# A change to a kernel

A Trainium2 kernel in Tile for eight cores. Each change is traced through the code before it is run; then its result is given, and at the end why.

## The inputs

From the reference program:

~~~python
D_MODEL = 1024
BATCH = 1
SEQ = 256
DEPTH = 1
DEC_BATCH = 1
DEC_SEQ = 1024
PAST_LEN = 128
N_ATTN_HEADS = 8
N_KV_HEADS = 2
ATTN_HEAD_DIM = 64
WINDOW = 128
ATTN_BLOCK = 128
ROPE_THETA = 10000.0
N_GLA_HEADS = 4
GLA_KEY_DIM = 64
GLA_VALUE_DIM = 128
GLA_GATE_RANK = 16
GLA_GATE_NORMALIZER = 16.0
GLA_CHUNK = 64
D_FF = 2816
EPS = 1e-6
ATTN_Q = N_ATTN_HEADS * ATTN_HEAD_DIM
ATTN_KV = N_KV_HEADS * ATTN_HEAD_DIM
GLA_QK = N_GLA_HEADS * GLA_KEY_DIM
GLA_V = N_GLA_HEADS * GLA_VALUE_DIM
MIX_WIDTH = ATTN_Q + GLA_V
IN_SPLIT_OFFSETS = [ATTN_Q, ATTN_Q + ATTN_KV, ATTN_Q + 2 * ATTN_KV, ATTN_Q + 2 * ATTN_KV + GLA_QK, ATTN_Q + 2 * ATTN_KV + 2 * GLA_QK, ATTN_Q + 2 * ATTN_KV + 2 * GLA_QK + GLA_V, ATTN_Q + 2 * ATTN_KV + 2 * GLA_QK + 2 * GLA_V, ATTN_Q + 2 * ATTN_KV + 2 * GLA_QK + 2 * GLA_V + GLA_GATE_RANK]
IN_PROJ_WIDTH = ATTN_Q + 2 * ATTN_KV + 2 * GLA_QK + 2 * GLA_V + 2 * GLA_GATE_RANK
kernel_name = 'hymba_swa_gla_macaron_encoder'
def setup_float32(seed: int = 0) -> dict:
    key = jax.random.key(0)
    ks = jax.random.split(key, 24)
    f32 = jnp.float32
    def w(k, shape, fan_in):
        return jax.random.normal(k, shape, f32) * (fan_in ** -0.5)
    def gain(k, shape):
        return 1.0 + 0.01 * jax.random.normal(k, shape, f32)
    return {
        'x_prompt': jax.random.normal(ks[0], (BATCH, SEQ, D_MODEL), f32),
        'x_sample': jax.random.normal(ks[1], (DEC_BATCH, DEC_SEQ, D_MODEL), f32),
        'norm_ffn1': gain(ks[2], (DEPTH, D_MODEL)),
        'w_ffn1_gate': w(ks[3], (DEPTH, D_MODEL, D_FF), D_MODEL),
        'w_ffn1_up': w(ks[4], (DEPTH, D_MODEL, D_FF), D_MODEL),
        'w_ffn1_down': w(ks[5], (DEPTH, D_FF, D_MODEL), D_FF),
        'norm_mix': gain(ks[6], (DEPTH, D_MODEL)),
        'w_in': w(ks[7], (DEPTH, D_MODEL, IN_PROJ_WIDTH), D_MODEL),
        'attn_sink': 0.5 * jax.random.normal(ks[8], (DEPTH, N_ATTN_HEADS), f32),
        'w_gla_decay_fwd': w(ks[9], (DEPTH, GLA_GATE_RANK, GLA_QK), GLA_GATE_RANK),
        'b_gla_decay_fwd': 0.1 * jax.random.normal(ks[10], (DEPTH, GLA_QK), f32),
        'w_gla_decay_bwd': w(ks[11], (DEPTH, GLA_GATE_RANK, GLA_QK), GLA_GATE_RANK),
        'b_gla_decay_bwd': 0.1 * jax.random.normal(ks[12], (DEPTH, GLA_QK), f32),
        'gla_out_norm': gain(ks[13], (DEPTH, GLA_VALUE_DIM)),
        'w_out': w(ks[14], (DEPTH, MIX_WIDTH, D_MODEL), MIX_WIDTH),
        'norm_ffn2': gain(ks[15], (DEPTH, D_MODEL)),
        'w_ffn2_gate': w(ks[16], (DEPTH, D_MODEL, D_FF), D_MODEL),
        'w_ffn2_up': w(ks[17], (DEPTH, D_MODEL, D_FF), D_MODEL),
        'w_ffn2_down': w(ks[18], (DEPTH, D_FF, D_MODEL), D_FF),
        'norm_final': gain(ks[19], (D_MODEL,)),
    }
def setup_float32(seed=0):
    import zlib
    import numpy as np
    out = dict(_drawn_inputs(seed))
    spreads = {}
    factors = {'norm_ffn1': 8.0,
     'norm_mix': 6.739,
     'attn_sink': 8.0,
     'b_gla_decay_fwd': 4.622,
     'b_gla_decay_bwd': 4.784,
     'gla_out_norm': 8.0,
     'norm_ffn2': 8.0,
     'norm_final': 5.676}
    for name, (base, spread) in spreads.items():
        noise = np.random.default_rng([zlib.crc32(name.encode()), seed]).standard_normal(out[name].shape)
        drawn = base * np.exp(spread * noise) if base else spread * noise
        out[name] = __import__('jax').numpy.asarray(drawn.astype(out[name].dtype))
    for name, factor in factors.items():
        out[name] = (out[name] * factor).astype(out[name].dtype)
    return out
def setup_inputs():
    return {k: jnp.asarray(v).astype(jnp.bfloat16) for k, v in setup_float32(0).items()}
~~~

## The kernel

This version passes the check below. Parts that the changes do not touch are left out, as marked.

~~~python
from contextlib import ExitStack
import numpy as np
import ml_dtypes
from concourse import bass, mybir
from concourse.libnrt import (
    PhysicalAddress,
    get_dma_mask_from_physical,
    logical_to_physical_core_id,
)
BF = mybir.dt.bfloat16
F32 = mybir.dt.float32
I32 = mybir.dt.int32
AF = mybir.ActivationFunctionType
OP = mybir.AluOpType
PE = mybir.EngineType.PE
ACT = mybir.EngineType.Activation
SP = mybir.EngineType.SP
POOL = mybir.EngineType.Pool
NT = 320
ARMS = 128
EPS = 1e-6
SUBS = ((128, 192), (0, 128))
BLK = ((0, 128), (128, 128), (256, 64))
# ... lines 24 to 95 left out
NWARM = 24
def kernel(tc, ins, outs):
    nc = tc.nc
    V, S, G, T, D = nc.vector, nc.scalar, nc.gpsimd, nc.tensor, nc.sync
    tabs = {k: nc.inline_tensor(a, name="tab_" + k) for k, a in _tables().items()}
    pid = D.partition_id()
    par = pid % 2
    def arm_peer(arm, lg):
        pp = logical_to_physical_core_id(lg, arm.node_id_4, trn_type="TRN2")
        pa = PhysicalAddress.from_phys(pp)
        mask = get_dma_mask_from_physical(arm.pa.phys, pp)
        return dict(pid=pa.pnc, routing_id=pa.rid, dma_engine_mask=mask)
    def incs(arm, src, dst):
        a = logical_to_physical_core_id(src, arm.node_id_4, trn_type="TRN2")
        b = logical_to_physical_core_id(dst, arm.node_id_4, trn_type="TRN2")
        return bin(get_dma_mask_from_physical(a, b)).count("1")
    with ExitStack() as es:
        sb = es.enter_context(tc.sbuf_pool(name="sb", bufs=1))
# ... lines 114 to 116 left out
        def bank(name, dt=F32):
            return pb.tile([128, 512 if dt == F32 else 1024], dt, name=name, tag="b")
        def dbank(name):
            return pg.tile([128, 2, 512], F32, name=name, tag="gu")
# ... lines 121 to 123 left out
        def st(shape, dt, name, tag=None, til=None):
            a, b = ph[0], ph[0] if til is None else til
            size = int(np.prod(shape[1:])) * (4 if dt == F32 else 2)
            size = -(-size // 32) * 32
            if tag in tags:
                off = tags[tag]
            else:
                off = 0
                for o, e in sorted((o, e) for o, e, x, y in placed if x <= b and a <= y):
                    if off + size <= o:
                        break
                    off = max(off, e)
                if tag:
                    tags[tag] = off
            placed.append((off, off + size, a, b))
            return sb.tile(shape, dt, name=name, tag=name, offset=off)
        def wt(shape, dt, name, tag):
            return wk.tile(shape, dt, name=name, tag=tag)
        last_mm = [None]
        def keep(t, n):
            for i in range(n):
                T.matmul(t[:, 1, 320:512], lhsT=ones[:], rhs=xm[:, i % 8, 0:192], start=True, stop=True)
        def mm(out, lhsT, rhs, start, stop):
            last_mm[0] = T.matmul(out, lhsT=lhsT, rhs=rhs, start=start, stop=stop)
        def bc(ap, n):
            return ap.unsqueeze(1).to_broadcast([ap.shape[0], n, ap.shape[1]])
        r1 = st([128, 8, NT], BF, "r1", til=9)
        r2 = [st([128, 4, 192], BF, "r2_0", til=9), st([128, 4, 192], BF, "r2_1", til=9), st([128, 8, 128], BF, "r2_2", til=9)]
        r3 = [st([128, 4, 192], BF, f"r3_{i}", til=9) for i in range(2)]
        YP = ((0, 512), (512, 384), (896, 128))
        r3e = [st([128, w], BF, f"r3e_{i}", til=9) for i, (_, w) in enumerate(YP)]
        nk = st([128, 2, 128], BF, "nk", til=9)
        nv = st([128, 2, 64], BF, "nv", til=9)
        pk = st([128, 3, 64], BF, "pk", til=9)
        pv = st([128, 3, 64], BF, "pv", til=9)
        gr = st([128, 3, 512], BF, "gr", til=9)
        grd = st([128, 3, 4], F32, "grd", til=9)
        fb0 = [st([128, 4, 512], BF, f"fb0{i}", til=9) for i in range(2)]
        fb = [None, st([128, 4, 1024], BF, "fb1", til=9), st([128, 2, 1024], BF, "fb2", til=9)]
        G.memset(pv[:], 0.0)
        shared = [r1, nk, nv, pk, pv, gr, grd, *r2, *r3, *r3e, *fb0, *fb[1:]]
        cc = es.enter_context(
            tc.collective(replica_groups=[list(range(8))], shared_outs=[t[:] for t in shared], sems=24)
        )
        sems = list(cc.sems)
        def pair_send(dst, src):
            sem = sems.pop()
            for arm in tc.SwitchCoreId([POOL], n=128):
                peer = dict(
                    pid=arm.pa.pnc ^ 1,
                    routing_id=arm.pa.rid,
                    dma_engine_mask=get_dma_mask_from_physical(arm.pa.phys, arm.pa.phys ^ 1),
                )
                cc.remote_dma(dst, src, remote_sem=sem, **peer)
            return lambda: cc.wait_inc(sem, 16, acquire=[dst])
        es.enter_context(tc.manual_schedule(engines={PE, ACT, SP, POOL}))
        xs = [st([128, 1024], BF, f"xs{b}") for b in range(2)]
# ... lines 181 to 186 left out
        def rows8(nm):
            return ins[nm][:].flatten().rearrange("(a b) -> a b", b=128)
        ones = st([128, 128], BF, "ones", til=9)
        V.memset(ones[:], 1.0)
# ... lines 191 to 196 left out
        FC = ((0, 2), (2, 4), (4, 6), (6, 8), (8, 10), (10, 11))
        def make_gu(i, til):
# ... lines 199 to 202 left out
            for c, (a, b) in enumerate(FC):
                for lst, nm in ((wg, "gate"), (wu, "up")):
                    src = ins[f"w_ffn{i}_{nm}"][0].rearrange("(k p) f -> p k f", p=128)
                    for kh in range(2 if i == 2 and b - a == 2 else 1):
                        ks = slice(4 * kh, 4 * kh + 4) if i == 2 and b - a == 2 else slice(0, 8)
                        loads.append((lst[c][:, ks, :], src[:, ks, a * 128 : b * 128]))
            def gate(k, f):
                c = [j for j, (a, b) in enumerate(FC) if a <= f < b][0]
                o = (f - FC[c][0]) * 128
                return wg[c][:, k, o : o + 128], wu[c][:, k, o : o + 128]
            return gate, loads
        def make_d(i, til):
            wd = [st([128, 1024], BF, f"w{i}d{k}", til=til) for k in range(11)]
            loads = [(wd[k][:], ins[f"w_ffn{i}_down"][0, k * 128 : k * 128 + 128, :]) for k in range(11)]
            return wd, loads
# ... lines 218 to 260 left out
        WK, WKS, WV, WGQ, WGK, WQ, WGG = 32, 160, 288, 608, 736, 864, 1120
# ... lines 262 to 264 left out
        G.tensor_copy(out=win[:, :, 96:160], in_=win[:, :, 32:96])
# ... lines 266 to 280 left out
        def pump(n):
            for o, i in late[:n]:
                d = D.dma_start(out=o, in_=i)
                tc.add_manual_dep(
                    d.ins,
                    last_mm[0].ins.name,
                    mybir.DependencyInfo(mybir.DependencyClass.Sync, mybir.DependencyReason.DATA),
                    reason="paced weight load",
                )
            del late[:n]
# ... lines 291 to 297 left out
        def warmup(n):
            for i in range(n):
                T.matmul(warm[:, i % 2, 0:128], lhsT=ones[:], rhs=ones[:], start=True, stop=True)
# ... lines 301 to 304 left out
        for src, o, n in ((xs[0], 0, 128), (xs[1], 128, 128), (xp, 256, 64)):
# ... lines 306 to 325 left out
        def rstat(ss, n, name, scale):
            ln = wt([128, NT], F32, "ln", "t1")
            S.activation(ln[:, 0:n], ss, AF.Ln, bias=eps[:], scale=scale)
            r = st([128, n], F32, name, til=ph[0] + (ph[0] == 3))
            S.activation(r[:], ln[:, 0:n], AF.Exp, scale=-0.5)
            return r
        ph[0] = 1
        h1 = st([128, 11, NT], BF, "h1", til=2)
        def gu1(gu, f, w):
            for k in range(8):
                mm(gu[:, w, 0:NT], gate1(k, f)[w], xg[:, k, :], k == 0, k == 7)
        def act1(gu, f):
            tmp = wt([128, 2, NT], BF, "gutmp", "t1")
            V.tensor_tensor(out=tmp[:], in0=gu[:, :, 0:NT], in1=bc(R1[:], 2), op=OP.mult)
            sl = wt([128, NT], BF, "slt", "t2")
            S.activation(sl[:], tmp[:, 0, :], AF.Silu)
            V.tensor_tensor(out=h1[:, f, :], in0=tmp[:, 1, :], in1=sl[:], op=OP.mult)
# ... lines 343 to 371 left out
        def down1(dn, m, ks):
            for k in ks:
                mm(dn[:, 0:NT], wd1[k][:, 128 * m : 128 * m + 128], h1[:, k, :], k == 0, k == 10)
                if m in (2, 4) and k == 4:
                    pump(2)
        def down1_out(dn, m):
            S.activation(s1[:, m, :], dn[:, 0:NT], AF.Copy, scale=0.5)
            V.scalar_tensor_tensor(
                out=x1[:, m, :], in0=dn[:, 0:NT], scalar=0.5, in1=xT[:, m, :], op0=OP.mult, op1=OP.add
            )
        def recv1(a, b):
            for m in range(a, b):
                V.tensor_tensor(out=x1[:, m, :], in0=x1[:, m, :], in1=r1[:, m, :], op=OP.add)
                if m not in XA:
                    V.tensor_scalar(out=xm[:, m, :], in0=x1[:, m, :], scalar1=gmix[:, m : m + 1], scalar2=None, op0=OP.mult)
        XA = ()
        def sq1(a, b):
            for m in range(a, b):
                if m in XA:
                    S.activation(xm[:, m, :], x1[:, m, :], AF.Copy, scale=gmix[:, m : m + 1])
                S.activation(xmq[:, m, :], x1[:, m, :], AF.Square)
        PIECES = ((0, 2), (2, 4), (4, 6), (6, 7), (7, 8))
# ... lines 394 to 396 left out
        for m in range(2):
            down1(dns[m], m, range(10, 11))
            down1_out(dns[m], m)
        waits = [pair_send(r1[:, 0:2, :], s1[:, 0:2, :])]
        for pi, (a, b) in enumerate(PIECES[1:], 1):
            for m in range(a, b):
                dn = bank("dn")
                down1(dn, m, range(11))
                down1_out(dn, m)
            waits.append(pair_send(r1[:, a:b, :], s1[:, a:b, :]))
            waits[pi - 1]()
            recv1(*PIECES[pi - 1])
            sq1(*PIECES[pi - 1])
        waits[4]()
        recv1(*PIECES[4])
        sq1(*PIECES[4])
        ph[0] = 3
        rT = st([128, NT], BF, "rT")
        G.memset(rT[:], 0.0)
        G.memset(rT[32:33, :], 1.0)
        va = st([128, 3, 64], BF, "va")
        gv = st([128, 3, 256], BF, "gv")
        G.memset(gv[64:128, 2, :], 0.0)
        amp = st([128, 4, 64], BF, "amp")
        G.memset(amp[64:128, :, :], 0.0)
        pr, ss = bank("pr"), bank("ss2")
        dk = dbank("dk")
        for k in range(8):
            mm(pr[:, 0:NT], win[:, k, 0:128], xm[:, k, :], k == 0, k == 7)
            for j, w in ((0, WK), (1, WKS)):
                mm(dk[:, j, 0:NT], win[:, k, w : w + 128], xm[:, k, :], k == 0, k == 7)
            mm(ss[:, 0:NT], ones[:], xmq[:, k, :], k == 0, k == 7)
        pump(2)
        R = rstat(ss[:, 0:NT], NT, "Rm", 1.0 / 1024)
        V.tensor_tensor(out=rT[0:32, :], in0=pr[0:32, 0:NT], in1=R[0:32, :], op=OP.mult)
        csR = st([128, 2, NT], BF, "csR")
        V.tensor_tensor(out=csR[:], in0=rope[:], in1=bc(R[:], 2), op=OP.mult)
        kt = wt([128, 2, NT], BF, "kt", "t1")
        V.tensor_tensor(out=kt[:], in0=dk[:, :, 0:NT], in1=csR[:], op=OP.mult)
        kr = st([128, NT], BF, "kr")
        V.tensor_tensor(out=kr[:], in0=kt[:, 0, :], in1=kt[:, 1, :], op=OP.add)
        def ring(name, sends, counts, acq):
            sem = sems.pop()
            for arm in tc.SwitchCoreId([POOL], n=ARMS):
                lg = arm.logical
                base, r = lg - lg % 8, lg % 8
                g, p = r // 2, r % 2
                for sh, dst, src in sends:
                    cc.remote_dma(dst, src, remote_sem=sem, **arm_peer(arm, base + 2 * ((g + sh) % 4) + p))
                tot = sum(n * incs(arm, base + 2 * ((g + j) % 4) + p, lg) for j, n in counts)
                cc.wait_inc(sem, tot, acquire=[a[:] for a in acq])
        ring(
            "k", [(1, nk[:, 0, :], kr[:, 128:256]), (3, nk[:, 1, :], kr[:, 0:128])]
            + [(3 - j, pk[:, j, :], kr[:, 256:320]) for j in range(3)], ((1, 2), (2, 1), (3, 2)), [nk, pk],
        )
        nm = st([128, 10], F32, "nm")
        den = st([128, 10], F32, "den")
        rden = st([128, 10], F32, "rden")
        oma = st([128, 2, NT], BF, "oma", til=4)
        omg = st([128, 2, NT], BF, "omg", til=4)
        def kpiece(b, j):
            i = b - 1 + j
            if i < 0:
                return nk[:, 0, :], nv[:, 0, :]
            if i > 1:
                return nk[:, 1, :], nv[:, 1, :]
            return kr[:, 128 * i : 128 * i + 128], va[:, i, :]
        JO = (0, 2, 1)
        def scores(b, hs):
            us_ = []
            for h in hs:
                e64 = slice(64 * (h % 2), 64 * (h % 2) + 64)
                sp = bank("sp")
                mm(sp[:, 0:256], ident, amask[:, 256 * b : 256 * b + 256], True, False)
                mm(sp[:, 384:385], ident, sinkb[:, h : h + 1], False, False)
                order = [1, 2, 0] if b == 0 else [0, 1, 2]
                for x, j in enumerate(order):
                    mm(
                        sp[:, 128 * JO[j] : 128 * JO[j] + 128], qr[e64, h // 2, 128 * b : 128 * b + 128], kpiece(b, j)[0][e64, :],
                        False, x == 2,
                    )
                us_.append((4 * b + h, sp))
            return us_
        def pscores():
            us_ = []
            for hp in range(2):
                sp = bank("sp")
                mm(sp[:, 64:256], ident, amask[:, 512:704], True, False)
                mm(sp[:, 256:257], ident, sinkb[:, 8 + hp : 9 + hp], False, False)
                for e in range(2):
                    e64 = slice(64 * e, 64 * e + 64)
                    for s in range(4):
                        rhs = kr[e64, 256:320] if s == 0 else pk[e64, s - 1, :]
                        mm(sp[e64, 64 * s : 64 * s + 64], qr[e64, hp, 256:320], rhs, False, s == 3)
                us_.append((8 + hp, sp))
            return us_
        def smax(units, w):
            for u, sp in units:
                V.tensor_reduce(out=nm[:, u : u + 1], in_=sp[:, 0 : w + 1], axis=mybir.AxisListType.X, op=OP.max, negate=True)
        def sexp(units, w):
            ps = []
            for u, sp in units:
                p_ = st([128, 386], BF, f"p_{u}", tag=f"p_{u % 4}{u // 8}")
                S.activation(p_[:, 0 : w + 1], sp[:, 0 : w + 1], AF.Exp, bias=nm[:, u : u + 1], accum_out=den[:, u : u + 1])
                ps.append((u, p_))
            return ps
        def snorm(ps, eng=V):
            u0, u1 = ps[0][0], ps[-1][0] + 1
            V.reciprocal(rden[:, u0:u1], den[:, u0:u1])
            out = []
            for u, p_ in ps:
                rd = st([128, 128], BF, f"rd_{u}", tag=f"rd_{u % 4}{u // 8}")
                eng.tensor_scalar(out=rd[:], in0=ident, scalar1=rden[:, u : u + 1], scalar2=None, op0=OP.mult)
                out.append((p_, rd))
            return out
        def probs(b, hs, ps):
            pts = []
            for h, (p_, rd) in zip(hs, ps):
                tp = bank("ptp")
                for j in range(3):
                    mm(tp[:, 128 * j : 128 * j + 128], p_[:, 128 * JO[j] : 128 * JO[j] + 128], rd[:], True, True)
                pt = st([128, 384], BF, f"pt{b}{h}", tag=f"pt{h}")
                if h % 2 != b:
                    S.copy(out=pt[:], in_=tp[:, 0:384])
                else:
                    V.tensor_copy(out=pt[:], in_=tp[:, 0:384])
                pts.append(pt)
            return pts
        def attend(b, pts):
            for h in range(4):
                e, hp = h % 2, h // 2
                for j in range(3):
                    mm(
                        oT[64 * e : 64 * e + 64, hp, 128 * b : 128 * b + 128], kpiece(b, j)[1],
                        pts[h][:, 128 * j : 128 * j + 128], j == 0, j == 2,
                    )
            (V.tensor_copy if b else S.copy)(out=oma[:, :, 128 * b : 128 * b + 128], in_=oT[:, :, 128 * b : 128 * b + 128])
        def pprobs(ps):
            pts = []
            for hp in range(2):
                p_, rd = ps[hp]
                tp = bank("ptp")
                for s in range(4):
                    mm(tp[0:64, 128 * s : 128 * s + 128], p_[:, 64 * s : 64 * s + 64], rd[:], True, True)
                pt = st([64, 512], BF, f"ptq{hp}")
                if hp == 0:
                    V.tensor_copy(out=pt[:], in_=tp[0:64, 0:512])
                else:
                    S.copy(out=pt[:], in_=tp[0:64, 0:512])
                pts.append(pt)
            return pts
        def pattend(pts):
            for hp in range(2):
                for e in range(2):
                    for s in range(4):
                        vv = va[0:64, 2, :] if s == 0 else pv[0:64, s - 1, :]
                        mm(
                            oT[64 * e : 64 * e + 64, hp, 256:320], vv, pts[hp][:, 128 * s + 64 * e : 128 * s + 64 * e + 64], s == 0, s == 3
                        )
            V.tensor_copy(out=oma[:, :, 256:320], in_=oT[:, :, 256:320])
        dq = dbank("dq")
        def qproj(j):
            for k in range(8):
                mm(dq[:, j, 0:NT], win[:, k, WQ + 128 * j : WQ + 128 * j + 128], xm[:, k, :], k == 0, k == 7)
        qproj(0)
        sn = bank("sn")
        for i, (o, n) in enumerate(BLK):
            for k in range(8):
                mm(sn[0:n, i : i + 1], xmq[:, k, o : o + n], ones[:, 0:1], k == 0, k == 7)
        z01, z2 = bank("z01"), bank("z2")
        for i, (o, n) in enumerate(BLK):
            dst = z01[:, 256 * i : 256 * i + 256] if i < 2 else z2[0:64, 0:256]
            mm(dst, rT[:, o : o + n], wdec[:], True, True)
        qproj(1)
        pump(2)
        la = st([128, 3, 256], BF, "la")
        zz = ((z01, 0, 128, 512), (z2, 2, 64, 256))
        abs_ = [st([128, w], F32, f"ab{i}") for zp, i, n, w in zz]
        for ab, (zp, i, n, w) in zip(abs_, zz):
            S.activation(ab[0:n, 0:w], zp[0:n, 0:w], AF.Abs)
        for ab, (zp, i, n, w) in zip(abs_, zz):
# ... lines 578 to 587 left out
        G.tensor_tensor(out=qc[:], in0=qraw[:], in1=bc(csR[:, 0, :], 2), op=OP.mult)
        rn = st([128, 3], F32, "rn")
        for c, n in ((slice(0, 2), 128), (slice(2, 3), 64)):
            S.activation(rn[0:n, c], sn[0:n, c], AF.Ln, bias=eps[0:n], scale=1.0 / 1024)
            S.activation(rn[0:n, c], rn[0:n, c], AF.Exp, scale=-0.5)
        dg = dbank("dg")
        for j, w in ((0, WGQ), (1, WGK)):
            for k in range(8):
                mm(dg[:, j, 0:NT], win[:, k, w : w + 128], xm[:, k, :], k == 0, k == 7)
        pump(3)
        gqk = st([128, 2, NT], BF, "gqk")
        V.tensor_tensor(out=gqk[:], in0=dg[:, :, 0:NT], in1=bc(R[:], 2), op=OP.mult)
        def vblock(i):
            o, n = BLK[i]
            dvi = bank("dvi")
            for k in range(8):
                mm(dvi[0:n, 0:320], xm[:, k, o : o + n], win[:, k, WV : WV + 320], k == 0, k == 7)
            return dvi
        def vout(i, dvi):
            n = BLK[i][1]
            S.activation(gv[0:n, i, :], dvi[0:n, 64:320], AF.Copy, scale=rn[0:n, i : i + 1])
            V.tensor_scalar(out=va[0:n, i, :], in0=dvi[0:n, 0:64], scalar1=rn[0:n, i : i + 1], scalar2=None, op0=OP.mult)
        vout(0, vblock(0))
        qp = dbank("qp")
        for j in range(2):
            mm(qp[:, j, 0:NT], cst[:, 128:256], qraw[:, j, :], True, True)
        pump(2)
        cb = dbank("cb")
        for i, (o, n) in enumerate(BLK):
            for d in range(2):
                tri = cst[:, 512 + 128 * d : 640 + 128 * d] if i < 2 else cst[0:64, 768 + 64 * d : 832 + 64 * d]
                ext = cst[:, 896:898] if i < 2 else cst[0:64, 898:900]
                lh = la[0:n, i, 128 * d : 128 * d + 128]
                mm(cb[:, d, o : o + n], lh, tri, True, True)
# ... lines 622 to 625 left out
        S.activation(e2[:], cb[:, :, 0:NT], AF.Exp, scale=-1.0)
        e1 = wt([128, 2, NT], BF, "e1", "t1")
        S.activation(e1[:], cb[:, :, 0:NT], AF.Exp, bias=ln8[:])
        dt_ = st([128, 2, 3], F32, "dt")
        scv = sc[:].rearrange("p d (a b) -> p d a b", b=2)
        V.tensor_tensor(out=dt_[:], in0=scv[:, :, :, 0], in1=scv[:, :, :, 1], op=OP.mult)
        gsd = st([128, 2, 2], F32, "gsd")
        V.tensor_tensor(out=gsd[:, :, 0:1], in0=dt_[:, :, 0:1], in1=dt_[:, :, 1:2], op=OP.mult)
        V.tensor_copy(out=gsd[:, :, 1:2], in_=dt_[:, :, 2:3])
        ke = st([128, 2, NT], BF, "ke")
        V.tensor_tensor(out=ke[:], in0=bc(gqk[:, 1, :], 2), in1=e2[:], op=OP.mult)
        dsc = st([128, 8, 128], BF, "dsc")
        scf = st([128, 2], F32, "scf")
# ... lines 639 to 641 left out
            for d in range(2):
                V.tensor_scalar(
                    out=dsc[:, 2 * i + d, :], in0=ident, scalar1=sc[:, d, 2 * i + 1 - d : 2 * i + 2 - d], scalar2=None, op0=OP.mult
                )
        for d in range(2):
            V.tensor_scalar(out=dsc[:, 6 + d, :], in0=ident, scalar1=scf[:, d : d + 1], scalar2=None, op0=OP.mult)
        ring("d", [(3 - j, grd[:, j, :], gsd[:].rearrange("p a b -> p (a b)")) for j in range(3)], ((1, 1), (2, 1), (3, 1)), [grd])
        qe = st([128, 2, NT], BF, "qe")
        V.tensor_tensor(out=qe[:], in0=bc(gqk[:, 0, :], 2), in1=e1[:], op=OP.mult)
        qs = wt([128, 2, NT], BF, "qs", "t1")
        V.tensor_tensor(out=qs[:], in0=qp[:, :, 0:NT], in1=bc(csR[:, 1, :], 2), op=OP.mult)
        qr = st([128, 2, NT], BF, "qr")
        V.tensor_tensor(out=qr[:], in0=qc[:], in1=qs[:], op=OP.add)
        vout(1, vblock(1))
        pump(3)
        vout(2, vblock(2))
        pump(3)
        ring(
            "v", [(1, nv[:, 0, :], va[:, 1, :]), (3, nv[:, 1, :], va[:, 0, :])]
            + [(3 - j, pv[0:64, j, :], va[0:64, 2, :]) for j in range(3)], ((1, 2), (2, 1), (3, 2)), [nv, pv],
        )
        kn = st([128, 8, 128], BF, "kn")
        ktp = [bank("ktpa"), bank("ktpb")]
        for c in range(8):
            i2, d = (c // 2, c % 2) if c < 6 else (c - 6, c - 6)
            pos = (0, 1, 2, 3, 6, 7, 4, 5)[c]
            o2, n2 = BLK[i2]
# ... lines 669 to 671 left out
        V.tensor_copy(out=kn[0:64, 6:8, :].rearrange("p a b -> p (a b)"), in_=ktp[1][0:64, 256:512])
        dgg = dbank("dgg")
        def ggproj(j):
            for k in range(8):
                mm(dgg[:, j, 0:NT], win[:, k, WGG + 128 * j : WGG + 128 * j + 128], xm[:, k, :], k == 0, k == 7)
        ggproj(0)
        C = st([128, 4, 3], F32, "C")
        grv = grd[:].rearrange("p j c -> p c j")
        for d in range(2):
            order = (2, 1, 0) if d == 0 else (0, 1, 2)
            q2 = slice(2 * d, 2 * d + 2)
            V.tensor_copy(out=C[:, q2, order[0]], in_=gm[:, 3 * d + order[0] : 3 * d + order[0] + 1].to_broadcast([128, 2]))
            V.tensor_scalar(
                out=C[:, q2, order[1]], in0=grv[:, q2, order[0]],
                scalar1=gm[:, 3 * d + order[1] : 3 * d + order[1] + 1], scalar2=None, op0=OP.mult,
            )
            V.scalar_tensor_tensor(
                out=C[:, q2, order[2]], in0=grv[:, q2, order[0]], scalar=gm[:, 3 * d + order[2] : 3 * d + order[2] + 1],
                in1=grv[:, q2, order[1]], op0=OP.mult, op1=OP.mult,
            )
        diag = st([128, 4, 3, 128], BF, "diag")
        for c in range(4):
            for j in range(3):
                (G if c % 2 else V).tensor_scalar(out=diag[:, c, j, :], in0=ident, scalar1=C[:, c, j : j + 1], scalar2=None, op0=OP.mult)
        kd = st([128, 2], F32, "kd")
        V.tensor_tensor(out=kd[:, 0:1], in0=sc[:, 0, 2:3], in1=dt_[:, 0, 0:1], op=OP.mult)
        V.tensor_tensor(out=kd[:, 1:2], in0=sc[:, 1, 1:2], in1=dt_[:, 1, 1:2], op=OP.mult)
        us, up = bank("us"), bank("up")
        def ustate(dst, parts):
            for h in range(2):
                for x, (c, i) in enumerate(parts):
                    n = BLK[i][1]
                    mm(
                        dst[64 * h : 64 * h + 64, :], kn[0:n, c, 64 * h : 64 * h + 64],
                        gv[0:n, i, 128 * h : 128 * h + 128], x == 0, x == len(parts) - 1,
                    )
        ustate(us[:, 0:128], ((4, 0), (2, 1)))
        ustate(us[:, 256:384], ((5, 1), (1, 0)))
        ustate(us[:, 128:256], ((6, 2),))
        ustate(us[:, 384:512], ((7, 2),))
        ustate(up[:, 0:128], ((0, 0),))
        ustate(up[:, 128:256], ((3, 1),))
        gs = st([128, 512], BF, "gs")
        S.copy(out=gs[:], in_=us[:])
        ring("g", [(3 - j, gr[:, j, :], gs[:]) for j in range(3)], ((1, 1), (2, 1), (3, 1)), [gr])
        Us = st([128, 2, 128], F32, "Us")
        S.activation(Us[:, 0, :], up[:, 0:128], AF.Copy, scale=sc[:, 0, 2:3])
        S.activation(Us[:, 1, :], up[:, 128:256], AF.Copy, scale=sc[:, 1, 1:2])
        ggproj(1)
        keep(dgg, 4)
        pump(3)
        ggr = st([128, 2, NT], BF, "ggr")
        V.tensor_tensor(out=ggr[:], in0=dgg[:, :, 0:NT], in1=bc(R[:], 2), op=OP.mult)
        sg = st([128, 2, NT], BF, "sg")
        gt = st([128, 2, NT], F32, "gt", tag="gt")
        gtb = st([128, 2, NT], BF, "gtb", tag="gtb")
        gmask = bc(cst[:, 1024:1280], 2)
# ... lines 729 to 738 left out
        def amask_mul(h):
            V.tensor_tensor(
                out=am[h][:].rearrange("p (a b) c -> p a (b c)", a=2),
                in0=aps[h][:].rearrange("p (a c) -> p a c", a=2), in1=gmask, op=OP.mult,
            )
# ... lines 744 to 747 left out
                mm(app[0:64, h, 64 * d : 64 * d + 64], ke[h64, d, 256:320], qe[h64, d, 256:320], True, True)
        sc1 = scores(1, (0, 1))
        for h in range(2):
            smax(sc1[h : h + 1], 384)
            amask_mul(h)
        e1a = sexp(sc1, 384)
        V.tensor_scalar(out=sg[:], in0=ggr[:], scalar1=-60.0, scalar2=None, op0=OP.max)
        S.activation(gt[:], sg[:], AF.Exp, scale=-1.0)
        sc1 = scores(1, (2, 3))
        smax(sc1, 384)
        e1a += sexp(sc1, 384)
        for d in range(2):
            V.tensor_tensor(
                out=amp[0:64].rearrange("p (h d) c -> p h d c", d=2)[:, :, d, :],
                in0=app[0:64, :, 64 * d : 64 * d + 64],
                in1=bc(cst[0:64, 1024 + 128 * d : 1088 + 128 * d], 2),
                op=OP.mult,
            )
        pump(3)
        ps1 = snorm(e1a, G)
        og = dbank("og")
        keep(og, 5)
        sin = [bank("sina"), bank("sinb")]
        for c in range(4):
            for j in range(3):
                dst = sin[c % 2][:, 128 * (c // 2) : 128 * (c // 2) + 128]
                mm(dst, diag[:, c, j, :], gr[:, j, 128 * c : 128 * c + 128], j == 0, j == 2)
        SS = {}
        for d in range(2):
            for i in range(3):
                SS[d, i] = st([128, 128], BF, f"SS{d}{i}")
                src = sin[i == 2][:, 128 * d : 128 * d + 128]
                sc_ = sc[:, d, 2 * i + d : 2 * i + d + 1]
                if i == 1 - d:
                    V.scalar_tensor_tensor(out=SS[d, i][:], in0=src, scalar=kd[:, d : d + 1], in1=Us[:, d, :], op0=OP.mult, op1=OP.add)
                elif i == 2:
                    S.activation(SS[d, i][:], src, AF.Copy, scale=sc_)
                else:
                    V.tensor_scalar(out=SS[d, i][:], in0=src, scalar1=sc_, scalar2=None, op0=OP.mult)
        S.activation(gt[:], gt[:], AF.Ln, bias=1.0)
        S.activation(gtb[:], gt[:], AF.Exp, scale=-1.0)
        psc = pscores()
        V.tensor_tensor(out=sg[:], in0=ggr[:], in1=gtb[:], op=OP.mult)
        smax(psc, 256)
        keep(og, 4)
        for h in range(2):
            h64 = slice(64 * h, 64 * h + 64)
            first = True
            for i in (2, 0, 1):
                o, n = BLK[i]
                for d in range(2):
                    rhs = am[h][:, 2 * i + d, :] if i < 2 else amp[:, 2 * h + d, :]
                    mm(og[:, h, o : o + n], gv[:, i, 128 * h : 128 * h + 128], rhs, first, False)
                    first = False
            for i, (o, n) in enumerate(BLK):
                for d in range(2):
                    mm(og[:, h, o : o + n], SS[d, i][h64, :], qe[h64, d, o : o + n], False, i == 2 and d == 1)
        pump(3)
        osq = st([128, 2, NT], BF, "osq")
        gt2 = st([128, 2, NT], BF, "gt2")
        oT = dbank("oT")
        epa = sexp(psc, 256)
        S.activation(osq[:], og[:, :, 0:NT], AF.Square)
        V.scalar_tensor_tensor(out=gt2[:], in0=og[:, :, 0:NT], scalar=ggla, in1=sg[:], op0=OP.mult, op1=OP.mult)
        pt1 = probs(1, (0, 1), ps1[0:2])
        keep(oT, 3)
        gln = st([128, 2, NT], BF, "gln", tag="gtb")
        glt = st([128, 2, NT], F32, "glt", tag="gt")
        for h in range(2):
            gss = bank("gss")
            mm(gss[:, 0:NT], ones[:], osq[:, h, :], True, True)
            S.activation(glt[:, h, :], gss[:, 0:NT], AF.Ln, bias=eps[:], scale=1.0 / 128)
        S.activation(gln[:], glt[:], AF.Exp, scale=-0.5)
        pt1 += probs(1, (2, 3), ps1[2:4])
        V.tensor_tensor(out=omg[:], in0=gt2[:], in1=gln[:], op=OP.mult)
        psp = snorm(epa, G)
        pump(3)
        keep(oT, 2)
        sc0 = scores(0, (0, 1))
        keep(oT, 3)
        smax(sc0, 384)
        attend(1, pt1)
        e0a = sexp(sc0, 384)
        ppt = pprobs(psp)
        sc0 = scores(0, (2, 3))
        smax(sc0, 384)
        pattend(ppt)
        pump(2)
        e0a += sexp(sc0, 384)
        ph[0] = 4
        wd2, ld2 = make_d(2, 9)
# ... lines 839 to 847 left out
        def oproj(si, bank_ap, ms):
            o, n = SUBS[si]
            for x, m in enumerate(ms):
                dst = bank_ap[:, x * n : x * n + n]
                for k in (2, 3, 0, 1):
                    mm(dst, wout[:, k, 128 * m : 128 * m + 128], omix[k][:, o : o + n], x == 0 and k == 2, k == 1 and x == len(ms) - 1)
            return ms, bank_ap[:, 0 : len(ms) * n].rearrange("p (m t) -> p m t", t=n)
        def oev(si, part):
            ms, ov = part
            sl_ = slice(ms[0], ms[-1] + 1)
            S.copy(out=s2[si][:, sl_, :], in_=ov)
        def oadd(si, part):
            ms, ov = part
            sl_ = slice(ms[0], ms[-1] + 1)
            V.tensor_tensor(out=x2[si][:, sl_, :], in0=ov, in1=x2[si][:, sl_, :], op=OP.add)
        def orecv(si, parts, r):
            base = parts[0][0][0]
            for ms, ov in parts:
                sl_ = slice(ms[0], ms[-1] + 1)
                V.tensor_tensor(out=x2[si][:, sl_, :], in0=x2[si][:, sl_, :], in1=r[:, ms[0] - base : ms[-1] + 1 - base, :], op=OP.add)
                for m in ms:
                    if m % 2 == 0:
                        V.tensor_scalar(out=xf[si][:, m, :], in0=x2[si][:, m, :], scalar1=gffn2[:, m : m + 1], scalar2=None, op0=OP.mult)
                    else:
                        S.activation(xf[si][:, m, :], x2[si][:, m, :], AF.Copy, scale=gffn2[:, m : m + 1])
        ps0 = snorm(e0a)
        da = dbank("opa")
        pa_ = [oproj(0, da[:, 0, :], (0, 1)), oproj(0, da[:, 1, :], (2, 3))]
        for p_ in pa_:
            oev(0, p_)
        wa = pair_send(r2[0][:], s2[0][:, 0:4, :])
        pt0 = probs(0, (0, 1, 2, 3), ps0)
        pump(3)
        pb_ = [oproj(0, bank("op_"), (4, 5)), oproj(0, bank("op_"), (6, 7))]
        for p_ in pb_:
            oev(0, p_)
        wb = pair_send(r2[1][:], s2[0][:, 4:8, :])
        attend(0, pt0)
        for p_ in pa_:
            oadd(0, p_)
        wa()
        orecv(0, pa_, r2[0])
        for p_ in pb_:
            oadd(0, p_)
        pc_ = [oproj(1, bank("op_"), (0, 1, 2, 3)), oproj(1, bank("op_"), (4, 5, 6, 7))]
        oev(1, pc_[0])
        wb()
        orecv(0, pb_, r2[1])
        oev(1, pc_[1])
        wc = pair_send(r2[2][:], s2[1][:])
        for p_ in pc_:
            oadd(1, p_)
# ... lines 900 to 902 left out
        def stat2(si):
            n = SUBS[si][1]
            for m0 in range(0, 8, 4):
                S.activation(xfq[si][:, m0 : m0 + 4, :], x2[si][:, m0 : m0 + 4, :], AF.Square)
            ss = bank("ss3")
            for k in range(8):
                mm(ss[:, 0:n], ones[:], xfq[si][:, k, :], k == 0, k == 7)
            R2[si] = rstat(ss[:, 0:n], n, f"R2_{si}", 1.0 / 1024)
        def gu2(si, f0, nf):
            n = SUBS[si][1]
            gu = dbank("gu2")
            for w in range(2):
                for f in range(f0, f0 + nf):
                    for k in range(8):
                        mm(gu[:, w, (f - f0) * n : (f - f0) * n + n], gate2(k, f)[w], xf[si][:, k, :], k == 0, k == 7)
            return gu
        def act2(si, f0, nf, gu):
            n = SUBS[si][1]
# ... lines 921 to 953 left out
        def yrecv(m0):
            waits[5 + m0 // 4]()
            V.tensor_tensor(out=y0[:, m0 : m0 + 4, :], in0=x2[0][:, m0 : m0 + 4, :], in1=r3[m0 // 4][:], op=OP.add)
            S.activation(y0q[:, m0 : m0 + 4, :], y0[:, m0 : m0 + 4, :], AF.Square)
        for m0 in range(0, 8, 4):
            for ma in (m0, m0 + 2):
# ... lines 960 to 968 left out
                if ma == 4:
                    yrecv(0)
            waits.append(pair_send(r3[m0 // 4][:], s3[0][:, m0 : m0 + 4, :]))
        g1 = gu2(1, 2, 3)
        yrecv(4)
# ... lines 974 to 979 left out
        OB = ((1, 0, 128), (2, 128, 64))
# ... lines 981 to 1003 left out
        def gather(parts, late_=False):
            js = [(sems.pop(), *p) for p in parts]
            for arm in tc.SwitchCoreId([POOL, SP], n=ARMS):
# ... lines 1007 to 1014 left out
                if r == 0:
                    for sem, buf, yo, n, sl, dsts in js:
                        cc.wait_inc(sem, sum(incs(arm, base + c, base) for c in range(8)), acquire=[buf[:]])
                        for dst, src in dsts:
                            D.dma_start(out=dst, in_=src)
# ... lines 1020 to 1042 left out
        for i, (c0, w) in enumerate(YP):
# ... lines 1044 to 1050 left out
            S.activation(s3[1][:, c0 : c0 + w], ye[:, 0:w], AF.Copy, scale=0.5)
            waits.append(pair_send(r3e[i][:], s3[1][:, c0 : c0 + w]))
        bsum = st([128, 1], F32, "bsum")
        for i, (c0, w) in enumerate(YP):
# ... lines 1055 to 1069 left out
~~~

## The check

Each version is built for the chip and then run in the instruction-level simulator with its race detector on. The run must end, and the outputs must be finite and agree with the reference within bounds. A version can fail by a data race, a semaphore race, a deadlock, NaN or inf, wrong values, a read of memory that it has not written, or a refusal by the build. The simulator fills memory that was never written with NaN and refuses most reads of bytes that still belong to an earlier tile. Tile gives a tile its slot at its first write; tiles of one tag take their slots in the order in which the code first writes them, while other ready work may be reordered; a deadlock over slots is found when the kernel is built. The race detector takes semaphore waits and drains, with what follows from them, as order. Queue order serves between TensorE's matmuls and transposes, except in the row-tile case below; on another engine it does not order a compute instruction's write after an earlier compute instruction's read, whatever the distance. It also counts as data races, when nothing orders them, two engines on one PSUM bank and 32-partition quadrant, reads included; two matmuls from different row tiles of one tiling mode into one bank and quadrant; and two Pool instructions in which different Q7 cores both read or both write the same 16 partitions, the cores being counted from each operand's start partition. A wait on an engine's compute instruction covers its earlier compute instructions. Most reads of SBUF or PSUM bytes last written under another tensor's name are refused, padding included.

## Change 1, to the kernel above

~~~diff
--- before.py
+++ after.py
@@ -152,16 +152,13 @@
         r3 = [st([128, 4, 192], BF, f"r3_{i}", til=9) for i in range(2)]
         YP = ((0, 512), (512, 384), (896, 128))
         r3e = [st([128, w], BF, f"r3e_{i}", til=9) for i, (_, w) in enumerate(YP)]
-        nk = st([128, 2, 128], BF, "nk", til=9)
-        nv = st([128, 2, 64], BF, "nv", til=9)
-        pk = st([128, 3, 64], BF, "pk", til=9)
-        pv = st([128, 3, 64], BF, "pv", til=9)
+        rk = st([128, 3, NT], BF, "rk", til=9)
+        rvf = st([128, 3, 100], F32, "rvf", til=9)
+        rv = [rvf[:, j, 0:96].bitcast(BF) for j in range(3)]
         gr = st([128, 3, 512], BF, "gr", til=9)
-        grd = st([128, 3, 4], F32, "grd", til=9)
         fb0 = [st([128, 4, 512], BF, f"fb0{i}", til=9) for i in range(2)]
         fb = [None, st([128, 4, 1024], BF, "fb1", til=9), st([128, 2, 1024], BF, "fb2", til=9)]
-        G.memset(pv[:], 0.0)
-        shared = [r1, nk, nv, pk, pv, gr, grd, *r2, *r3, *r3e, *fb0, *fb[1:]]
+        shared = [r1, rk, rvf, gr, *r2, *r3, *r3e, *fb0, *fb[1:]]
         cc = es.enter_context(
             tc.collective(replica_groups=[list(range(8))], shared_outs=[t[:] for t in shared], sems=24)
         )
@@ -414,7 +411,9 @@
         rT = st([128, NT], BF, "rT")
         G.memset(rT[:], 0.0)
         G.memset(rT[32:33, :], 1.0)
-        va = st([128, 3, 64], BF, "va")
+        vxf = st([128, 100], F32, "vxf")
+        va = vxf[:, 0:96].bitcast(BF).rearrange("p (a b) -> p a b", b=64)
+        G.memset(vxf[64:128, 64:96], 0.0)
         gv = st([128, 3, 256], BF, "gv")
         G.memset(gv[64:128, 2, :], 0.0)
         amp = st([128, 4, 64], BF, "amp")
@@ -426,7 +425,6 @@
             for j, w in ((0, WK), (1, WKS)):
                 mm(dk[:, j, 0:NT], win[:, k, w : w + 128], xm[:, k, :], k == 0, k == 7)
             mm(ss[:, 0:NT], ones[:], xmq[:, k, :], k == 0, k == 7)
-        pump(2)
         R = rstat(ss[:, 0:NT], NT, "Rm", 1.0 / 1024)
         V.tensor_tensor(out=rT[0:32, :], in0=pr[0:32, 0:NT], in1=R[0:32, :], op=OP.mult)
         csR = st([128, 2, NT], BF, "csR")
@@ -435,20 +433,18 @@
         V.tensor_tensor(out=kt[:], in0=dk[:, :, 0:NT], in1=csR[:], op=OP.mult)
         kr = st([128, NT], BF, "kr")
         V.tensor_tensor(out=kr[:], in0=kt[:, 0, :], in1=kt[:, 1, :], op=OP.add)
-        def ring(name, sends, counts, acq):
+        def ring(dst, src):
             sem = sems.pop()
             for arm in tc.SwitchCoreId([POOL], n=ARMS):
                 lg = arm.logical
                 base, r = lg - lg % 8, lg % 8
                 g, p = r // 2, r % 2
-                for sh, dst, src in sends:
-                    cc.remote_dma(dst, src, remote_sem=sem, **arm_peer(arm, base + 2 * ((g + sh) % 4) + p))
-                tot = sum(n * incs(arm, base + 2 * ((g + j) % 4) + p, lg) for j, n in counts)
-                cc.wait_inc(sem, tot, acquire=[a[:] for a in acq])
-        ring(
-            "k", [(1, nk[:, 0, :], kr[:, 128:256]), (3, nk[:, 1, :], kr[:, 0:128])]
-            + [(3 - j, pk[:, j, :], kr[:, 256:320]) for j in range(3)], ((1, 2), (2, 1), (3, 2)), [nk, pk],
-        )
+                for j in range(3):
+                    cc.remote_dma(dst[:, j, :], src[:], remote_sem=sem, **arm_peer(arm, base + 2 * ((g + 3 - j) % 4) + p))
+                tot = sum(incs(arm, base + 2 * ((g + j) % 4) + p, lg) for j in (1, 2, 3))
+                cc.wait_inc(sem, tot, acquire=[dst[:]])
+        ring(rk, kr)
+        pump(1)
         nm = st([128, 10], F32, "nm")
         den = st([128, 10], F32, "den")
         rden = st([128, 10], F32, "rden")
@@ -457,9 +453,9 @@
         def kpiece(b, j):
             i = b - 1 + j
             if i < 0:
-                return nk[:, 0, :], nv[:, 0, :]
+                return rk[:, 2, 128:256], rv[2][:, 64:128]
             if i > 1:
-                return nk[:, 1, :], nv[:, 1, :]
+                return rk[:, 0, 0:128], rv[0][:, 0:64]
             return kr[:, 128 * i : 128 * i + 128], va[:, i, :]
         JO = (0, 2, 1)
         def scores(b, hs):
@@ -486,7 +482,7 @@
                 for e in range(2):
                     e64 = slice(64 * e, 64 * e + 64)
                     for s in range(4):
-                        rhs = kr[e64, 256:320] if s == 0 else pk[e64, s - 1, :]
+                        rhs = kr[e64, 256:320] if s == 0 else rk[e64, s - 1, 256:320]
                         mm(sp[e64, 64 * s : 64 * s + 64], qr[e64, hp, 256:320], rhs, False, s == 3)
                 us_.append((8 + hp, sp))
             return us_
@@ -549,7 +545,7 @@
             for hp in range(2):
                 for e in range(2):
                     for s in range(4):
-                        vv = va[0:64, 2, :] if s == 0 else pv[0:64, s - 1, :]
+                        vv = va[0:64, 2, :] if s == 0 else rv[s - 1][0:64, 128:192]
                         mm(
                             oT[64 * e : 64 * e + 64, hp, 256:320], vv, pts[hp][:, 128 * s + 64 * e : 128 * s + 64 * e + 64], s == 0, s == 3
                         )
@@ -559,6 +555,7 @@
             for k in range(8):
                 mm(dq[:, j, 0:NT], win[:, k, WQ + 128 * j : WQ + 128 * j + 128], xm[:, k, :], k == 0, k == 7)
         qproj(0)
+        pump(1)
         sn = bank("sn")
         for i, (o, n) in enumerate(BLK):
             for k in range(8):
@@ -568,7 +565,7 @@
             dst = z01[:, 256 * i : 256 * i + 256] if i < 2 else z2[0:64, 0:256]
             mm(dst, rT[:, o : o + n], wdec[:], True, True)
         qproj(1)
-        pump(2)
+        pump(1)
         la = st([128, 3, 256], BF, "la")
         zz = ((z01, 0, 128, 512), (z2, 2, 64, 256))
         abs_ = [st([128, w], F32, f"ab{i}") for zp, i, n, w in zz]
@@ -594,7 +591,7 @@
         for j, w in ((0, WGQ), (1, WGK)):
             for k in range(8):
                 mm(dg[:, j, 0:NT], win[:, k, w : w + 128], xm[:, k, :], k == 0, k == 7)
-        pump(3)
+            pump(1)
         gqk = st([128, 2, NT], BF, "gqk")
         V.tensor_tensor(out=gqk[:], in0=dg[:, :, 0:NT], in1=bc(R[:], 2), op=OP.mult)
         def vblock(i):
@@ -608,10 +605,10 @@
             S.activation(gv[0:n, i, :], dvi[0:n, 64:320], AF.Copy, scale=rn[0:n, i : i + 1])
             V.tensor_scalar(out=va[0:n, i, :], in0=dvi[0:n, 0:64], scalar1=rn[0:n, i : i + 1], scalar2=None, op0=OP.mult)
         vout(0, vblock(0))
+        pump(1)
         qp = dbank("qp")
         for j in range(2):
             mm(qp[:, j, 0:NT], cst[:, 128:256], qraw[:, j, :], True, True)
-        pump(2)
         cb = dbank("cb")
         for i, (o, n) in enumerate(BLK):
             for d in range(2):
@@ -629,7 +626,7 @@
         dt_ = st([128, 2, 3], F32, "dt")
         scv = sc[:].rearrange("p d (a b) -> p d a b", b=2)
         V.tensor_tensor(out=dt_[:], in0=scv[:, :, :, 0], in1=scv[:, :, :, 1], op=OP.mult)
-        gsd = st([128, 2, 2], F32, "gsd")
+        gsd = vxf[:, 96:100].rearrange("p (a b) -> p a b", b=2)
         V.tensor_tensor(out=gsd[:, :, 0:1], in0=dt_[:, :, 0:1], in1=dt_[:, :, 1:2], op=OP.mult)
         V.tensor_copy(out=gsd[:, :, 1:2], in_=dt_[:, :, 2:3])
         ke = st([128, 2, NT], BF, "ke")
@@ -645,7 +642,6 @@
                 )
         for d in range(2):
             V.tensor_scalar(out=dsc[:, 6 + d, :], in0=ident, scalar1=scf[:, d : d + 1], scalar2=None, op0=OP.mult)
-        ring("d", [(3 - j, grd[:, j, :], gsd[:].rearrange("p a b -> p (a b)")) for j in range(3)], ((1, 1), (2, 1), (3, 1)), [grd])
         qe = st([128, 2, NT], BF, "qe")
         V.tensor_tensor(out=qe[:], in0=bc(gqk[:, 0, :], 2), in1=e1[:], op=OP.mult)
         qs = wt([128, 2, NT], BF, "qs", "t1")
@@ -653,13 +649,10 @@
         qr = st([128, 2, NT], BF, "qr")
         V.tensor_tensor(out=qr[:], in0=qc[:], in1=qs[:], op=OP.add)
         vout(1, vblock(1))
-        pump(3)
+        pump(2)
         vout(2, vblock(2))
-        pump(3)
-        ring(
-            "v", [(1, nv[:, 0, :], va[:, 1, :]), (3, nv[:, 1, :], va[:, 0, :])]
-            + [(3 - j, pv[0:64, j, :], va[0:64, 2, :]) for j in range(3)], ((1, 2), (2, 1), (3, 2)), [nv, pv],
-        )
+        pump(1)
+        ring(rvf, vxf)
         kn = st([128, 8, 128], BF, "kn")
         ktp = [bank("ktpa"), bank("ktpb")]
         for c in range(8):
@@ -675,8 +668,9 @@
             for k in range(8):
                 mm(dgg[:, j, 0:NT], win[:, k, WGG + 128 * j : WGG + 128 * j + 128], xm[:, k, :], k == 0, k == 7)
         ggproj(0)
+        pump(2)
         C = st([128, 4, 3], F32, "C")
-        grv = grd[:].rearrange("p j c -> p c j")
+        grv = rvf[:, :, 96:100].rearrange("p j c -> p c j")
         for d in range(2):
             order = (2, 1, 0) if d == 0 else (0, 1, 2)
             q2 = slice(2 * d, 2 * d + 2)
@@ -713,13 +707,13 @@
         ustate(up[:, 128:256], ((3, 1),))
         gs = st([128, 512], BF, "gs")
         S.copy(out=gs[:], in_=us[:])
-        ring("g", [(3 - j, gr[:, j, :], gs[:]) for j in range(3)], ((1, 1), (2, 1), (3, 1)), [gr])
+        ring(gr, gs)
         Us = st([128, 2, 128], F32, "Us")
         S.activation(Us[:, 0, :], up[:, 0:128], AF.Copy, scale=sc[:, 0, 2:3])
         S.activation(Us[:, 1, :], up[:, 128:256], AF.Copy, scale=sc[:, 1, 1:2])
         ggproj(1)
         keep(dgg, 4)
-        pump(3)
+        pump(1)
         ggr = st([128, 2, NT], BF, "ggr")
         V.tensor_tensor(out=ggr[:], in0=dgg[:, :, 0:NT], in1=bc(R[:], 2), op=OP.mult)
         sg = st([128, 2, NT], BF, "sg")
@@ -751,11 +745,13 @@
             smax(sc1[h : h + 1], 384)
             amask_mul(h)
         e1a = sexp(sc1, 384)
+        pump(2)
         V.tensor_scalar(out=sg[:], in0=ggr[:], scalar1=-60.0, scalar2=None, op0=OP.max)
         S.activation(gt[:], sg[:], AF.Exp, scale=-1.0)
         sc1 = scores(1, (2, 3))
         smax(sc1, 384)
         e1a += sexp(sc1, 384)
+        pump(2)
         for d in range(2):
             V.tensor_tensor(
                 out=amp[0:64].rearrange("p (h d) c -> p h d c", d=2)[:, :, d, :],
@@ -763,7 +759,6 @@
                 in1=bc(cst[0:64, 1024 + 128 * d : 1088 + 128 * d], 2),
                 op=OP.mult,
             )
-        pump(3)
         ps1 = snorm(e1a, G)
         og = dbank("og")
         keep(og, 5)
@@ -787,6 +782,7 @@
         S.activation(gt[:], gt[:], AF.Ln, bias=1.0)
         S.activation(gtb[:], gt[:], AF.Exp, scale=-1.0)
         psc = pscores()
+        pump(2)
         V.tensor_tensor(out=sg[:], in0=ggr[:], in1=gtb[:], op=OP.mult)
         smax(psc, 256)
         keep(og, 4)
@@ -802,8 +798,8 @@
             for i, (o, n) in enumerate(BLK):
                 for d in range(2):
                     mm(og[:, h, o : o + n], SS[d, i][h64, :], qe[h64, d, o : o + n], False, i == 2 and d == 1)
-        pump(3)
         osq = st([128, 2, NT], BF, "osq")
+        pump(2)
         gt2 = st([128, 2, NT], BF, "gt2")
         oT = dbank("oT")
         epa = sexp(psc, 256)
@@ -819,9 +815,9 @@
             S.activation(glt[:, h, :], gss[:, 0:NT], AF.Ln, bias=eps[:], scale=1.0 / 128)
         S.activation(gln[:], glt[:], AF.Exp, scale=-0.5)
         pt1 += probs(1, (2, 3), ps1[2:4])
+        pump(2)
         V.tensor_tensor(out=omg[:], in0=gt2[:], in1=gln[:], op=OP.mult)
         psp = snorm(epa, G)
-        pump(3)
         keep(oT, 2)
         sc0 = scores(0, (0, 1))
         keep(oT, 3)
@@ -829,6 +825,7 @@
         attend(1, pt1)
         e0a = sexp(sc0, 384)
         ppt = pprobs(psp)
+        pump(2)
         sc0 = scores(0, (2, 3))
         smax(sc0, 384)
         pattend(ppt)
@@ -877,7 +874,6 @@
             oev(0, p_)
         wa = pair_send(r2[0][:], s2[0][:, 0:4, :])
         pt0 = probs(0, (0, 1, 2, 3), ps0)
-        pump(3)
         pb_ = [oproj(0, bank("op_"), (4, 5)), oproj(0, bank("op_"), (6, 7))]
         for p_ in pb_:
             oev(0, p_)
~~~

### Trace

1. The diff, in order.
- Shared tiles: `nk`, `nv`, `pk`, `pv`, `grd` go. `rk` [128,3,320] BF and `rvf` [128,3,100] F32 come, with `rv[j]` as bf16 views of `rvf`. The `pv` memset goes.
- `va` becomes a bf16 view of `vxf` [128,100] F32. A Pool memset of `vxf[64:128, 64:96]` is added.
- `ring(dst, src)` sends one whole tile to three peers, and ring "k" uses `rk`, `kr`.
- `kpiece`, `pscores` and `pattend` read slots of `rk` and `rv`.
- `gsd` becomes `vxf[:, 96:100]`. Ring "d" goes, and ring "v" becomes `ring(rvf, vxf)`. `grv` reads `rvf[:, :, 96:100]`.
- Ring "g" becomes `ring(gr, gs)`.
- `pump` calls move and shrink.

2. Slot arithmetic of the new ring. Group g sends slot j to group (g+3-j)%4, so receiver g' holds in slot j the data of g'+1+j. Slot 0 comes from the next group, slot 1 from two on, slot 2 from the previous.
- Old `nk[:, 0]` came by shift 1, from the previous group, and held `kr[:, 128:256]`. New: `rk[:, 2, 128:256]`, the same data.
- Old `nk[:, 1]` came by shift 3, from the next group, and held `kr[:, 0:128]`. New: `rk[:, 0, 0:128]`, the same.
- Old `pk[:, j]` used shift 3-j with columns 256:320, and `rk[e64, s - 1, 256:320]` agrees for s = 1, 2, 3.
- With b=64 in the rearrange of `va`, blocks 0, 1, 2 start at 0, 64, 128. All match.

3. Does the wait count fit the new sends? Each receiver gets exactly one DMA from each of g+1, g+2, g+3. `tot` sums `incs(...)` over j in (1, 2, 3), once each, with sender and receiver in the same argument order as before. The old k counts 2, 1, 2 reflected five sends; now there are three. Each ring pops its own semaphore, and one fewer is popped in all, so no two rings share one and 24 still covers them.

4. Shapes. `rk[:, j, :]` is [128,320], as is `kr[:]`. `rvf[:, j, :]` is [128,100] F32, as is `vxf[:]`. `gr[:, j, :]` and `gs[:]` are [128,512] BF. The dtypes agree, so there is no cast.

5. Is every byte of `vxf` written before it is sent?
- F32 columns 0:64 are bf16 0:128, blocks 0 and 1. `vout(0)` and `vout(1)` write all 128 partitions.
- Columns 64:96 are block 2: `vout(2)` writes partitions 0:64, and the memset writes 64:128.
- Columns 96:100 are the four `gsd` values: `gsd[:, :, 0:1]` writes 96 and 98, `gsd[:, :, 1:2]` writes 97 and 99.

Nothing is left as NaN. The names stay `vxf` and `rvf`, since the bf16 forms are views and not new tiles. The memset bytes and the DVE bytes of block 2 lie on different partitions.

6. Who orders those writers before the remote read? The three writes by `vout`, both `gsd` writes and the memset come earlier in the program, and Tile tracks accesses to `vxf` and makes the semaphores. No write to `vxf` follows `ring(rvf, vxf)`, so no write meets the sends in flight. `kr` has one writer, the whole-width add, before its ring. `acquire=[dst[:]]` covers all three slots for the matmul reads and for `grv`.

7. Did removing the `pv` memset remove an ordering or initial value that was needed? Now all 128 partitions of every slot arrive by DMA, and no local instruction writes `rk` or `rvf`, so an early peer cannot collide with one.

8. Engine rules. A PE operand `rv[2][:, 64:128]` starts at partition 0. In bf16 elements slot 2 starts at 400, byte 800, and the piece starts at byte 928, element-aligned. The partition comes from dim 0 alone, as the Trainium skill's SBUF page requires; the later dim is a unit step inside the row. DVE writing bf16 into SBUF does not fall under PSUM's 4-byte write rule. The Pool memset starts at partition 64, as does the `gv` memset, and writes bytes that no other Pool instruction writes.

9. Could the later arrival of the `grd` data deadlock? `C` now waits on `ring(rvf, vxf)`, whose sends need `va` and `gsd`, all upstream. The Pool diagonals follow that ring, and `ring(gr, gs)` follows them; `gs` needs `kn`, `gv` and PSUM `us`, none of which needs a later Pool instruction. Every core sends before it waits, in the same ring order k, v, g. No `bank` or `dbank` is added or moved, so the order of first writes by tag stands.

10. Pumps. In the changed places the old total is 2+2+3+2+3+3+3+3+3+3+3 = 30. The new one is 1+1+1, then 1 in each of two trips of the `for j, w` loop (the indentation puts it inside), then 1+2+1+2+1+2+2+2+2+2+2, which is 24. Before phase 4 the printed calls give 4 from `down1` plus 24 plus the unchanged 2: 30 against 33 before. Does some weight then stay unloaded? The FFN2 gate/up list has 5·4+2 = 22 loads by the printed loop, if all of it is in `late`; the filling of `late`, and any pump or flush in the unprinted lines, is left out. With 22, eight loads remain for the output projection and others. No printed line shows a shortfall. No cumulative count runs ahead of the old one (3 against 4 after `qproj(1)`, 9 against 15 after `vout(2)`, 20 against 24 after `osq`), so no load writes over bytes earlier than before. Each still depends on an existing `last_mm`.

11. Space. The resident tiles lose 512+256+384+384+64 = 1600 B and gain 1920+1216 = 3136 B, so 1536 B more. Phase 3 trades 384+32 for 416, no change. `_tables` and other tiles are left out, so the total cannot be formed.

12. Weighing. Slot map, counts, coverage of `vxf` and ordering all close. The riskiest new access is the whole-tile send of `vxf`, closed by `G.memset(vxf[64:128, 64:96], 0.0)` with the `va` and `gsd` writes. The remaining doubt is the six fewer pumped loads against an unprinted list length. The forecast is that the version passes.

Verdict before the run: it passes the check (chance of passing: 83 in 100).

### Result

The version passed the check.

## Why change 1 passed

A near version produced NaN or inf:

~~~text
concourse.bass_interp.WorkerFailure: Worker process crashed during simulation: 3 (exit code 1), 7 (exit code 1), 8 (exit code 1)
Worker 3 raised bass_rust.NonfiniteError: vx_1392 has 3 nan elements, 0.01171875%
(The other workers' errors are in this exception's `raised`, and on stderr.)
~~~

From that version to this one (the hunks that bear on the fault; 3 others are left out):

~~~diff
--- before.py
+++ after.py
@@ -154,9 +154,10 @@
         r3e = [st([128, w], BF, f"r3e_{i}", til=9) for i, (_, w) in enumerate(YP)]
         rk = st([128, 3, NT], BF, "rk", til=9)
-        rv = st([128, 3, 200], BF, "rv", til=9)
+        rvf = st([128, 3, 100], F32, "rvf", til=9)
+        rv = [rvf[:, j, 0:96].bitcast(BF) for j in range(3)]
         gr = st([128, 3, 512], BF, "gr", til=9)
         fb0 = [st([128, 4, 512], BF, f"fb0{i}", til=9) for i in range(2)]
         fb = [None, st([128, 4, 1024], BF, "fb1", til=9), st([128, 2, 1024], BF, "fb2", til=9)]
-        shared = [r1, rk, rv, gr, *r2, *r3, *r3e, *fb0, *fb[1:]]
+        shared = [r1, rk, rvf, gr, *r2, *r3, *r3e, *fb0, *fb[1:]]
         cc = es.enter_context(
             tc.collective(replica_groups=[list(range(8))], shared_outs=[t[:] for t in shared], sems=24)
@@ -411,7 +412,7 @@
         G.memset(rT[:], 0.0)
         G.memset(rT[32:33, :], 1.0)
-        vx = st([128, 200], BF, "vx")
-        va = vx[:, 0:192].rearrange("p (a b) -> p a b", b=64)
-        G.memset(vx[64:128, 128:192], 0.0)
+        vxf = st([128, 100], F32, "vxf")
+        va = vxf[:, 0:96].bitcast(BF).rearrange("p (a b) -> p a b", b=64)
+        G.memset(vxf[64:128, 64:96], 0.0)
         gv = st([128, 3, 256], BF, "gv")
         G.memset(gv[64:128, 2, :], 0.0)
@@ -626,5 +627,5 @@
         scv = sc[:].rearrange("p d (a b) -> p d a b", b=2)
         V.tensor_tensor(out=dt_[:], in0=scv[:, :, :, 0], in1=scv[:, :, :, 1], op=OP.mult)
-        gsd = vx[:, 192:200].bitcast(F32).rearrange("p (a b) -> p a b", b=2)
+        gsd = vxf[:, 96:100].rearrange("p (a b) -> p a b", b=2)
         V.tensor_tensor(out=gsd[:, :, 0:1], in0=dt_[:, :, 0:1], in1=dt_[:, :, 1:2], op=OP.mult)
         V.tensor_copy(out=gsd[:, :, 1:2], in_=dt_[:, :, 2:3])
@@ -652,5 +653,5 @@
         vout(2, vblock(2))
         pump(1)
-        ring(rv, vx)
+        ring(rvf, vxf)
         kn = st([128, 8, 128], BF, "kn")
         ktp = [bank("ktpa"), bank("ktpb")]
~~~

The likeliest break was packing two dtypes into one tile for one send. The ring carries bf16 `va` and fp32 `gsd` together, and the dtype of the view that the send reads, here the tile's own since `src[:]` takes no bitcast, decides how it reads the bytes.

The near version declared `vx = st([128, 200], BF, "vx")` and wrote `gsd` through `vx[:, 192:200].bitcast(F32)`. Its `ring(rv, vx)` then read each fp32 as two bf16 elements. The low half is arbitrary mantissa bits, and its exponent field can be all ones. The message fits: 3 of 128·200 = 25,600 elements is 0.01171875%, on a tile named `vx`. Eight fp32 halves per partition include four low halves, 512 in all; if their bits are uniform, about two should read as NaN. The reader is likely the remote send; the message names no instruction.

Here `vxf = st([128, 100], F32, "vxf")` makes `gsd` ordinary fp32, and each bf16 pair is read as one fp32. Its exponent comes from the upper bf16, so finite values stay finite. `G.memset(vxf[64:128, 64:96], 0.0)` covers the remaining part of block 2. The matmuls read only bf16 views of 0:96, never the fp32 columns.

That NaN elements of `vx`, in the dtype in which it was read, are refused here comes from the message. A same-dtype copy moves the same bytes; on a chip the near version was not run.

The trace in hindsight. The forecast was right. Steps 2, 3, 5 and 6 close the slot map, counts, coverage and order; recounts agree: 30 and 24 pumps, 1600 B against 3136 B, byte 928. The deciding question was not put: step 4 compares shapes and stops at "The dtypes agree, so there is no cast", and step 5's NaN remark concerns unwritten bytes. Neither asks how fp32 bits or bf16 pairs look in the dtype of the view that the send reads. The `memset` that step 12 names is not what separates this version from the near one. Step 10 rests on the left-out filling of `late` and step 11 on unprinted tiles; the pass settles both for the simulator.

To carry over. When a change packs fp32 and bf16 values into one tile that is sent whole, check what each value's bits look like in the dtype of the view through which the send reads them, which is the tile's declared dtype only without a bitcast: fp32 halves read as bf16 can be NaN, while finite bf16 pairs read as fp32 stay finite.
